# A change to a kernel

A Trainium2 kernel in Tile for eight cores. Each change is traced through the code before it is run; then its result is given, and at the end why.

## The inputs

From the reference program:

~~~python
D_MODEL = 1024
BATCH = 1
SEQ = 512
DEPTH = 2
CHUNK = 64
LEFT_CHUNKS = 8
BAND = LEFT_CHUNKS + 1
N_HEADS = 16
HEAD_DIM = D_MODEL // N_HEADS
D_ATT = N_HEADS * HEAD_DIM
REL_CLIP = 128
N_REL = 2 * REL_CLIP + 1
D_RNN = ((4 * D_MODEL // 3 + 127) // 128) * 128
RNN_BLOCKS = 16
RNN_BLOCK_DIM = D_RNN // RNN_BLOCKS
CONV_WIDTH = 4
LRU_C = 8.0
D_FF = ((8 * D_MODEL // 3 + 127) // 128) * 128
EPS = 1e-6
IN_SPLITS = (D_RNN, 2 * D_RNN, 2 * D_RNN + D_ATT, 2 * D_RNN + 2 * D_ATT,
             2 * D_RNN + 3 * D_ATT, 2 * D_RNN + 3 * D_ATT + D_MODEL)
D_IN = 2 * D_RNN + 3 * D_ATT + 2 * D_MODEL
kernel_name = "hybrid_rglru_chunkattn_macaron"
~~~

The reference program's inputs, by name, type and shape, before any split over the cores:

~~~text
x: bfloat16 [1, 512, 1024]
norm_ffn1: bfloat16 [2, 1024]
ffn1_w_gate: bfloat16 [2, 1024, 2816]
ffn1_w_up: bfloat16 [2, 1024, 2816]
ffn1_w_down: bfloat16 [2, 2816, 1024]
norm_mix: bfloat16 [2, 1024]
w_in: bfloat16 [2, 1024, 7936]
gate_bias: bfloat16 [2, 2048]
conv_w: bfloat16 [2, 4, 1408]
conv_b: bfloat16 [2, 1408]
rg_w_a: bfloat16 [2, 16, 88, 88]
rg_b_a: bfloat16 [2, 1408]
rg_w_x: bfloat16 [2, 16, 88, 88]
rg_b_x: bfloat16 [2, 1408]
rg_lambda: bfloat16 [2, 1408]
w_up_a: bfloat16 [2, 1408, 1024]
q_gain: bfloat16 [2, 64]
k_gain: bfloat16 [2, 64]
rel_table: bfloat16 [2, 16, 257]
w_up_b: bfloat16 [2, 1024, 1024]
w_out: bfloat16 [2, 1024, 1024]
norm_ffn2: bfloat16 [2, 1024]
ffn2_w_gate: bfloat16 [2, 1024, 2816]
ffn2_w_up: bfloat16 [2, 1024, 2816]
ffn2_w_down: bfloat16 [2, 2816, 1024]
~~~

## The kernel

This version passes the check below.

~~~python
import contextlib
import concourse.bass as bass
from concourse import mybir
BF = mybir.dt.bfloat16
F32 = mybir.dt.float32
HF = mybir.dt.float16
XS = 0.0625
PRIORITY = {}
ALU = mybir.AluOpType
AF = mybir.ActivationFunctionType
AX = mybir.AxisListType
CORES = ("core_a", "core_b", "hbm")
L = 2
S = 512
H = 256
D = 1024
EPS = 1e-6
FFT = (8, 8, 6)
FFB = (0, 8, 16)
def input_shard_spec():
    last3 = (None, None, CORES)
    last2 = (None, CORES)
    return {
        "ffn1_w_gate": last3, "ffn1_w_up": last3, "ffn1_w_down": last3,
        "ffn2_w_gate": last3, "ffn2_w_up": last3, "ffn2_w_down": last3,
        "norm_mix": last2, "norm_ffn2": last2,
        "conv_w": last3, "conv_b": last2,
        "rg_w_a": (None, CORES, None, None), "rg_w_x": (None, CORES, None, None),
        "rg_b_a": last2, "rg_b_x": last2, "rg_lambda": last2,
        "w_up_a": last3, "w_up_b": last3, "w_out": last3,
        "rel_table": (None, CORES, None),
    }
def kernel(tc, ins, outs):
    nc = tc.nc
    with contextlib.ExitStack() as st:
        Kernel(tc, nc, st, ins, outs[0]).run()
class Kernel:
    def __init__(self, tc, nc, st, ins, out):
        self.tc, self.nc, self.ins, self.out = tc, nc, ins, out
        self.V, self.A, self.G, self.P, self.Y = nc.vector, nc.scalar, nc.gpsimd, nc.tensor, nc.sync
        self.c = st.enter_context(tc.sbuf_pool(name="const", bufs=1))
        self.w = st.enter_context(tc.sbuf_pool(name="work", bufs=2))
        psum = st.enter_context(tc.psum_pool(name="ps", bufs=1))
        self.banks = [(0.0, psum.tile([128, 512], F32, name=f"bank{i}")) for i in range(8)]
        self.tasks, self.loads, self.lastmm = [], [], None
        self.reset_model()
        c = self.c.tile
        self.hx = c([128, 8, S], HF, name="hx")
        self.hn = c([128, 8, S], HF, name="hn")
        self.aall = c([128, 22, S], HF, name="aall")
        self.zall = c([128, 11, S], HF, name="zall")
        self.oall = c([128, 2, 8, H], HF, name="oall")
        self.mall = c([128, 8, S], HF, name="mall")
        self.ssall = c([128, 2, 8, 2], F32, name="ssall")
        self.cc = st.enter_context(tc.collective(
            replica_groups=[list(range(8))],
            shared_outs=[self.hx[:], self.aall[:], self.zall[:], self.oall[:], self.mall[:], self.ssall[:]],
            sems=72,
        ))
        self.nsem = 0
    def spawn(self, gen, cls, hh):
        name = gen.__name__
        self.tasks.append(dict(gen=gen, lab=name, lab2=f"{name}{self.layer[hh]}{hh}", cls=cls, hh=hh, ready=self.t, ev=None, kind="N", n=len(self.tasks)))
    def pri(self, t):
        return PRIORITY.get(t["lab"], 0.0) + PRIORITY.get(t["lab2"], 0.0)
    def fire(self, ev, t=None):
        self.events[ev] = self.t if t is None else t
    def loop(self):
        while self.tasks:
            best = None
            for t in self.tasks:
                if t["ev"] is not None:
                    if t["ev"] not in self.events:
                        continue
                    t["ready"], t["ev"] = max(t["ready"], self.events[t["ev"]]), None
                start = max(t["ready"], self.clk["pe"] - 0.05) if t["kind"] == "P" else t["ready"]
                key = (start + self.pri(t), t["cls"], self.prog[t["hh"]], t["n"])
                if best is None or key < best[0]:
                    best = (key, t)
            if best is None:
                raise RuntimeError(f"waiting for {[t['ev'] for t in self.tasks]}")
            t = best[1]
            key = (max(t["ready"], self.clk["pe"] - 0.05) if t["kind"] == "P" else t["ready"],)
            self.pump(key[0])
            if t["kind"] == "P" and key[0] - self.clk["pe"] > 1.0 and min(x[0] for x in self.banks) < self.clk["pe"]:
                self.t = 0.0
                p = self.bank()
                for _ in range(int((key[0] - self.clk["pe"] - 0.2) * 0.5 / 0.33)):
                    self.columns(384, self.clk["pe"])
                    self.nc.tensor.matmul(p[:, 0:384], self.zero[:, 0:128], self.zero[:], start=True, stop=True)
                self.banks.append((self.clk["pe"], p))
            self.t, self.task = t["ready"], t
            pe0 = self.clk["pe"]
            try:
                r = next(t["gen"])
            except StopIteration:
                self.tasks.remove(t)
                continue
            if self.clk["pe"] > pe0:
                self.prog[t["hh"]] += self.work
                self.work = 0.0
            t["kind"], t["ev"] = r if isinstance(r, tuple) else (r, None)
            t["ready"] = self.t
    def pump(self, now):
        while self.loads and (self.loads[0][3] is None or self.loads[0][3] in self.events):
            if self.clk["dma"] > now + max(self.depth + PRIORITY.get(self.span, 0.0), 0.3) or now < self.lastload + 0.6:
                return
            self.lastload = now
            x = self.loads.pop(0)
            if x[0] == ("mixv", 0):
                self.span = "depth1"
            if x[0] == ("gu", 0, 2):
                self.depth, self.span = 1.5, "depth2"
            if x[0] == ("mixq", 1):
                self.span = "depth3"
            self.clk["dma"] = max(self.clk["dma"], now + 1.5) + x[2]
            x[1](self.lastmm if now > 18.0 else None)
            self.loaded[x[0]] = self.clk["dma"] + 1.5
    def need(self, tag):
        while any(x[0] == tag for x in self.loads):
            x = self.loads.pop(0)
            self.clk["dma"] = max(self.clk["dma"], self.t + 1.5) + x[2]
            x[1](None)
            self.loaded[x[0]] = self.clk["dma"] + 1.5
        self.t = max(self.t, self.loaded.get(tag, 0.0))
    def op(self, eng, dur, t=None):
        start = max(self.clk[eng], (self.t if t is None else t) + 0.13)
        self.clk[eng] = self.t = start + dur
        return self.t
    def bank(self):
        n = min(range(len(self.banks)), key=lambda i: self.banks[i][0])
        t, p = self.banks.pop(n)
        self.t = max(self.t, t)
        return p
    def free(self, p):
        self.banks.append((self.t + 0.1, p))
    def bcast(self, parts, acquire, t=None):
        sem = self.cc.sems[self.nsem]
        self.nsem += 1
        inc = 0
        nbytes = 0
        for out, in_, pat, sizes in parts:
            inc += self.cc.remote_dma_broadcast_einops(out, in_, remote_sem=sem, repeat=pat, sizes=sizes)
            n = 8
            for d in in_.shape:
                n *= d
            nbytes += n * mybir.dt.size(in_.dtype)
        self.cc.wait_inc(sem, inc, acquire=[acquire])
        t = self.t if t is None else t
        self.clk["pool"] = max(self.clk["pool"], t + 0.1) + 0.05 * len(parts)
        self.clk["dma"] = max(self.clk["dma"], self.clk["pool"] + 0.4) + nbytes / 360e3
        return self.clk["dma"] + 0.25
    def mm(self, out, lhsT, rhs, start, stop):
        self.lastmm = self.nc.tensor.matmul(out, lhsT, rhs, start=start, stop=stop)
        self.columns(rhs.shape[-1], self.t)
        return self.lastmm
    def columns(self, n, t):
        start = max(self.clk["pe"], t + 0.1)
        k = int((start + 8.72) / 3.4133)
        busy = self.ticks.get(k - 1, 0) >= 3060
        d = n / (1200 if not busy else 2400 if self.ticks.get(k - 2, 0) < 3060 else 1950)
        self.ticks[k] = self.ticks.get(k, 0) + n
        self.clk["pe"] = start + d
        self.work += d
    def pe_done(self):
        self.t = self.clk["pe"] + 0.06
    @staticmethod
    def free_size(ap):
        n = 1
        for d in ap.shape[1:]:
            n *= d
        return n
    def act(self, out, in_, func, bias=0.0, scale=1.0, accum_out=None, t=None, table=0.0):
        kw = {} if accum_out is None else dict(accum_out=accum_out)
        i = self.lastact = self.nc.scalar.activation(out=out, in_=in_, func=func, bias=bias, scale=scale, **kw)
        ptr = not isinstance(bias, float) or not isinstance(scale, float)
        self.op("act", table + 0.06 + self.free_size(out) * 0.83e-3 + 0.09 * ptr + 0.09 * (accum_out is not None), t)
        return i
    def vcost(self, out, rate, t):
        self.op("dve", 0.065 + self.free_size(out) * 1.05e-3 / rate, t)
    def stt(self, out, in0, scalar, in1, op0, op1, t=None):
        self.vcost(out, 1, t)
        return self.V.scalar_tensor_tensor(out=out, in0=in0, scalar=scalar, in1=in1, op0=op0, op1=op1)
    def tt(self, out, in0, in1, op, rate=1, t=None):
        self.vcost(out, rate, t)
        return self.V.tensor_tensor(out=out, in0=in0, in1=in1, op=op)
    def ts(self, out, in0, scalar1, scalar2, op0, op1=None, rate=2, t=None):
        self.vcost(out, rate, t)
        kw = {} if op1 is None else dict(op1=op1)
        return self.V.tensor_scalar(out=out, in0=in0, scalar1=scalar1, scalar2=scalar2, op0=op0, **kw)
    def cp(self, out, in_, rate=1, t=None):
        self.vcost(out, rate, t)
        return self.V.tensor_copy(out, in_)
    def gtt(self, out, in0, in1, op, t=None):
        self.op("pool", 0.255 + self.free_size(out) * 1.665e-3, t)
        return self.G.tensor_tensor(out=out, in0=in0, in1=in1, op=op)
    def square(self, opt, out, in_, rate):
        opt = PRIORITY.get(opt, 0)
        if opt == 1:
            self.gtt(out, in_, in_, ALU.mult)
        elif opt == 2:
            self.tt(out, in_, in_, ALU.mult, rate=rate)
        else:
            self.act(out, in_, AF.Square)
    def pow(self, out, in_):
        self.op("pool", 0.4 + 0.155 * self.free_size(out))
        return self.G.tensor_tensor(out=out, in0=in_, in1=self.mh[:, 0:self.free_size(out)], op=ALU.pow)
    def reset_model(self):
        self.clk = dict(pe=0.0, dve=0.0, act=0.0, pool=0.0, dma=0.0)
        self.t, self.work, self.lastload = 0.0, 0.0, 0.0
        self.ticks = {}
        self.events, self.loaded = {}, {}
        self.prog = [0.0, 5.0]
        self.layer = [0, 0]
        self.depth, self.span = 3.0, "depth0"
    def setup(self):
        c, ins, Y, A, G, V = self.c.tile, self.ins, self.Y, self.A, self.G, self.V
        xv = ins["x"][0].rearrange("(a p) d -> p a d", p=128)
        self.alloc_weights()
        self.xt = self.spare[:, 0:4096].rearrange("p (a d) -> p a d", a=4)
        wg, wu, wd = self.W[0, 1]
        g8 = c([8, 128], BF, name="g8")
        Y.dma_start(out=g8[:], in_=ins["norm_ffn1"][0].rearrange("(k p) -> k p", p=128))
        A.dma_start(out=self.xt[:, 0], in_=xv[:, 0])
        Y.dma_start(out=self.xt[:, 1], in_=xv[:, 1])
        A.dma_start(out=wg, in_=ins["ffn1_w_gate"][0].rearrange("(k p) c -> p k c", p=128))
        Y.dma_start(out=wu, in_=ins["ffn1_w_up"][0].rearrange("(k p) c -> p k c", p=128))
        Y.dma_start(out=self.xt[:, 2:4], in_=xv[:, 2:4])
        self.nc.scalar.preload_act_table_set("exp_and_others")
        ident = self.ident = c([128, 128], BF, name="ident")
        flip = self.flip = c([128, 128], BF, name="flip")
        for t, base, step in ((ident, 0, -1), (flip, -127, 1)):
            G.memset(t[:], 0.0)
            G.affine_select(out=t[:], in_=t[:], compare_op=ALU.not_equal, fill=1.0, base=base,
                            pattern=[[step, 128]], channel_multiplier=1)
        self.zero = c([128, 384], BF, name="zero")
        V.memset(self.zero[:], 0.0)
        self.ones = c([128, 1], BF, name="ones")
        V.memset(self.ones[:], 1.0)
        self.hsel = c([128, 2], BF, name="hsel")
        V.memset(self.hsel[:], 0.0)
        V.memset(self.hsel[0:64, 0:1], 1.0)
        V.memset(self.hsel[64:128, 1:2], 1.0)
        self.mh = c([128, 8], F32, name="mh")
        V.memset(self.mh[:], -0.5)
        self.r128 = c([32, 128], BF, name="r128")
        V.memset(self.r128[:], 0.0)
        V.memset(self.pad, 0.0)
        self.g0 = c([128, 8], F32, name="g0")
        p = self.bank()
        pb = p[:].bitcast(BF)
        self.P.transpose(pb[:, 0:8], g8[:], ident[0:8, 0:8])
        V.tensor_scalar(out=self.g0[:], in0=pb[:, 0:8], scalar1=XS, scalar2=None, op0=ALU.mult)
        self.free(p)
        self.xbuf = c([88, 2, 3 + S], HF, name="xbuf")
        self.cw = c([88, L, 4, 2, 88], BF, name="cw")
        V.memset(self.xbuf[:, :, 0:3], 0.0)
        self.hr = c([88, 2, S], F32, name="hr")
        self.kT = c([128, S], HF, name="kT")
        self.vt = c([128, 4, 128], HF, name="vt")
        self.xT = c([128, S], F32, name="xT")
        self.xo = c([128, 4, 128], BF, name="xo")
        self.r88 = c([32, 88], BF, name="r88")
        self.rq = c([4, 64], BF, name="rq")
        self.rt = c([4, 257], BF, name="rt")
        self.junk = self.spare2[:, 1024:2048]
    def load_early(self):
        ins, G, r128 = self.ins, self.G, self.r128
        G.dma_start(out=r128[17:19], in_=ins["norm_mix"][:, :])
        G.dma_start(out=r128[19:21], in_=ins["norm_ffn2"][:, :])
        G.dma_start(out=self.rt[:], in_=ins["rel_table"][:, :, :].rearrange("l h n -> (l h) n"))
        rq = self.rq
        G.dma_start(out=rq[0:2], in_=ins["q_gain"][:, :])
        G.dma_start(out=rq[2:4], in_=ins["k_gain"][:, :])
        G.dma_start(out=self.r88[0:16], in_=ins["conv_w"][:, :, :].rearrange("l j (b p) -> (l j b) p", p=88))
        self.pid = self.Y.partition_id()
        self.apid = self.A.partition_id()
    def load_params(self):
        ins, Y, G = self.ins, self.Y, self.G
        r88, r128 = self.r88, self.r128
        pid = self.pid
        Y.dma_start(out=r128[16:17], in_=ins["norm_ffn1"][1:2, bass.ds(pid * 128, 128)])
        Y.dma_start(out=r128[21:25], in_=ins["gate_bias"][:, :].rearrange("l (g d) -> (l g) d", g=2)[:, bass.ds(pid * 128, 128)])
        for n, k in enumerate(("conv_b", "rg_b_a", "rg_b_x", "rg_lambda")):
            (Y if n else G).dma_start(out=r88[16 + 4 * n:20 + 4 * n], in_=ins[k][:, :].rearrange("l (b p) -> (l b) p", p=88))
    def params(self):
        c, V, ident = self.c.tile, self.V, self.ident
        p = self.bank()
        pb = p[:].bitcast(BF)
        for a in range(4):
            self.P.transpose(pb[:, 128 * a:128 * a + 128], self.xo[:, a, :], ident[:])
        self.P.transpose(pb[:88, 512:544], self.r88[:], ident[0:32, 0:32])
        self.P.transpose(pb[:, 544:576], self.r128[:], ident[0:32, 0:32])
        for h in range(2):
            self.P.transpose(pb[64 * h:64 * h + 64, 576:580], self.rq[:], ident[0:4, 0:4])
        V.tensor_copy(self.xT[:], pb[:, 0:512])
        self.p88 = c([88, 32], F32, name="p88")
        V.tensor_copy(self.p88[:], pb[:88, 512:544])
        self.p128 = c([128, 36], F32, name="p128")
        V.tensor_copy(self.p128[:], pb[:, 544:580])
        self.free(p)
        self.gb = c([128, 4], F32, name="gb")
        V.tensor_scalar(out=self.gb[:], in0=self.p128[:, 21:25], scalar1=0.5, scalar2=None, op0=ALU.mult)
        self.qg = c([128, 2], F32, name="qg")
        V.tensor_scalar(out=self.qg[:], in0=self.p128[:, 32:34], scalar1=0.125, scalar2=None, op0=ALU.mult)
        self.rb = c([88, 8], F32, name="rb")
        V.tensor_scalar(out=self.rb[:], in0=self.p88[:, 20:28], scalar1=0.5, scalar2=None, op0=ALU.mult)
    def decays(self):
        c, V = self.c.tile, self.V
        lam = self.p88[:, 28:32]
        t1, t2, t3 = (c([88, 4], F32, name=f"sp{i}") for i in range(3))
        self.c1 = c([88, 4], F32, name="c1")
        self.c2 = c([88, 4], F32, name="c2")
        self.stt(t1[:], lam, -1.0, lam, ALU.mult, ALU.min)
        self.act(t2[:], t1[:], AF.Exp)
        self.act(t3[:], t2[:], AF.Ln, bias=1.0, table=1.3)
        self.op("act", 1.3)
        yield "N"
        V.tensor_scalar(out=t1[:], in0=lam, scalar1=-1.0, scalar2=0.0, op0=ALU.mult, op1=ALU.max)
        V.tensor_tensor(out=t2[:], in0=t1[:], in1=t3[:], op=ALU.add)
        V.tensor_scalar(out=self.c1[:], in0=t2[:], scalar1=-4.0, scalar2=None, op0=ALU.mult)
        V.tensor_scalar(out=self.c2[:], in0=t2[:], scalar1=-8.0, scalar2=None, op0=ALU.mult)
    def setup_bias(self):
        c, V, G = self.c.tile, self.V, self.G
        rt = self.rt
        ext = c([4, 384], BF, name="ext")
        V.tensor_copy(ext[:, 0:128], rt[:, 256:257].to_broadcast([4, 128]))
        V.tensor_copy(ext[:, 128:383], rt[:, 255:0:-1])
        V.memset(ext[:, 383:384], 0.0)
        dram = self.nc.dram_tensor("rel_ext", [4, 384], BF, kind="Internal")
        self.Y.dma_start(out=dram[:, :], in_=ext[:])
        self.rel_ext = dram
    def load_toep(self):
        dram = self.rel_ext
        self.toep = self.spare2[:, 0:1024].rearrange("p (n c) -> p n c", n=4)
        for n in range(4):
            self.Y.dma_start(out=self.toep[:, n, :], in_=bass.AP(tensor=dram, offset=n * 384, ap=[[1, 128], [1, 256]]))
        self.bias = self.c.tile([128, 4, 4, 128], BF, name="bias")
    def bias_tiles(self, n):
        V = self.V
        p = self.bank()
        self.mm(p[:, 0:256], self.flip[:], self.toep[:, n, :], True, True)
        V.tensor_copy(self.bias[:, n, 2:4, :], p[:, 0:256].rearrange("p (a b) -> p a b", a=2))
        V.tensor_copy(self.bias[:, n, 0:2, :], p[:, 0:1].unsqueeze(2).to_broadcast([128, 2, 128]))
        V.memset(self.bias[0:64, n, 3, 64:128], -1e30)
        self.free(p)
    def alloc_weights(self):
        c = self.c.tile
        self.W = {}
        for f in (1, 2):
            gu = c([128, 2, 8, 352], BF, name=f"wgu{f}")
            ws = (gu[:, 0], gu[:, 1], c([128, 22, 128], BF, name=f"wd{f}"))
            self.spare = gu[:].rearrange("p a k c -> p (a k c)")
            self.spare2 = ws[2][:].rearrange("p s c -> p (s c)")
            for l in range(L):
                self.W[l, f] = ws
        mx = dict(
            a=c([128, 8, 2, 120], BF, name="wab"), c=c([128, 8, 128], BF, name="wc"),
            q=c([128, 8, 5, 128], BF, name="wq"),
            ua=c([128, 11, 128], BF, name="ua"), ub=c([128, 8, 128], BF, name="ub"),
            o=c([128, 8, 128], BF, name="wo"),
            ra=c([88, 2, 88], BF, name="ra"), rx=c([88, 2, 88], BF, name="rx"))
        for l in range(L):
            self.W[l, "m"] = mx
        self.pad = mx["a"][:, :, :, 88:96]
    def q(self, tag, out, in_, cost, gate=None):
        def emit(after):
            d = self.Y.dma_start(out=out, in_=in_())
            if after is not None:
                self.tc.add_manual_dep(d.ins, after.ins.name, mybir.DependencyInfo(mybir.DependencyClass.Sync, mybir.DependencyReason.DATA), reason="pace")
        self.loads.append((tag, emit, cost, gate))
    def q_gu(self, l, f, gate=None):
        wg, wu, _ = self.W[l, f]
        for k in (0, 4):
            for w, n in ((wg, "gate"), (wu, "up")):
                self.q(("gu", l, f), w[:, k:k + 4], lambda k=k, n=n: self.ins[f"ffn{f}_w_{n}"][l].rearrange("(k p) c -> p k c", p=128)[:, k:k + 4], 1.1, gate)
    def q_down(self, l, f, gate=None):
        wd = self.W[l, f][2]
        for F, B, t in zip(FFT, FFB, range(3)):
            def src(F=F, t=t):
                v = self.ins[f"ffn{f}_w_down"][l].rearrange("(r c) n -> r c n", c=352)[:, 128 * t:128 * t + 16 * F, :]
                return v.rearrange("r (q f) n -> r q f n", q=16)
            self.q(("down", l, f), wd[:, B:B + F, :], src, 0.75, gate)
    def q_mix(self, l, gate=None):
        w, ins = self.W[l, "m"], self.ins
        wi = lambda: ins["w_in"][l].rearrange("(k p) c -> p k c", p=128)
        col = lambda mul, base, n: (lambda: wi()[:, :, bass.ds(self.pid * mul + base, n)])
        g = f"free:in:{gate}" if gate is not None else None
        for n in range(2):
            self.q(("mixq", l), w["q"][:, :, n, :], col(128, 2816 + 1024 * n, 128), 1.45, g)
        for b in range(2):
            self.q(("mixa", l), w["a"][:, :, b, 0:88], col(176, 88 * b, 88), 1.0, g)
            self.q(("mixa", l), w["a"][:, :, b, 96:120], col(176, 1408 + 88 * b + 64, 24), 0.45, g)
        self.q(("mixv", l), w["q"][:, :, 2, :], col(128, 2816 + 2048, 128), 1.45, g)
        for b in range(2):
            self.q(("mixc", l), w["c"][:, :, 64 * b:64 * b + 64], col(176, 1408 + 88 * b, 64), 0.73, g)
        for n in (3, 4):
            self.q(("mixg", l), w["q"][:, :, n, :], col(128, 2816 + 1024 * n, 128), 1.45, g)
        g = f"free:mix:{gate}" if gate is not None else None
        self.q(("rg", l), w["ra"][:], lambda: ins["rg_w_a"][l].rearrange("b i j -> i b j"), 0.17, g)
        self.q(("rg", l), w["rx"][:], lambda: ins["rg_w_x"][l].rearrange("b i j -> i b j"), 0.17, g)
        for b in range(2):
            self.q(("up", l), w["ua"][64 * b:64 * b + 64],
                   lambda b=b: ins["w_up_a"][l].rearrange("(r b q s) c -> b r q s c", r=8, b=2, q=8)[b], 0.55, g)
        self.q(("up", l), w["ub"][:], lambda: ins["w_up_b"][l].rearrange("(p s) c -> p s c", s=8), 0.8, g)
        self.q(("up", l), w["o"][:], lambda: ins["w_out"][l].rearrange("(p s) c -> p s c", s=8), 0.8, g)
    def start(self, hh):
        xt = self.xt
        ss = self.w.tile([128, 2], F32, name="ss0")
        def squares():
            for j in range(2):
                yield ("N", f"x{2 * hh + j}")
                self.act(self.junk, xt[:, 2 * hh + j], AF.Square, accum_out=ss[:, j:j + 1])
            yield "N"
            yield from self.rnorm(0, 1, hh, ss)
        self.spawn(squares(), 0, hh)
        for a in (2 * hh, 2 * hh + 1):
            yield ("P", f"x{a}")
            p = self.bank()
            pb = p[:].bitcast(BF).rearrange("p (k t) -> p k t", k=8)
            for k in range(8):
                self.P.transpose(pb[:, k, :], xt[:, a, 128 * k:128 * k + 128], self.ident[:])
            self.op("pe", 0.5)
            yield "N"
            self.tt(self.hx[:, :, 128 * a:128 * a + 128], pb, self.g0[:].unsqueeze(2).to_broadcast([128, 8, 128]), ALU.mult)
            self.free(p)
        self.fire(f"hx:0:1:{hh}")
    def rnorm(self, l, f, hh, tot=None):
        key = f"{l}:{f}:{hh}"
        T = slice(H * hh, H * hh + H)
        e = self.w.tile([128, 2], F32, name="e", bufs=4)
        if tot is None:
            yield ("N", f"ss:{key}")
            tot = self.w.tile([128, 2], F32, name="tot")
            self.V.tensor_reduce(out=tot[:], in_=self.ssall[:, hh].rearrange("p r t -> p t r"), op=ALU.add, axis=AX.X)
            self.op("dve", 0.085)
        self.ts(e[:], tot[:], 1.0 / D, EPS, ALU.mult, ALU.add)
        r = self.w.tile([128, 2], HF, name="r")
        self.pow(r[:], e[:])
        self.e[l, f, hh] = e
        yield "P"
        p = self.bank()
        for j in range(2):
            self.mm(p[:, 128 * j:128 * j + 128], r[:, j:j + 1].to_broadcast([128, 128]), self.ident[:], True, True)
        self.pe_done()
        yield "N"
        R = self.R[hh] = self.w.tile([128, H], HF, name=f"R{hh}")
        self.act(R[:], p[:, 0:H], AF.Copy, scale=1.0 / XS)
        self.free(p)
        self.fire(f"R:{key}")
        yield ("N", f"hx:{key}")
        for c in range(4):
            self.tt(self.hn[:, 2 * c:2 * c + 2, T], self.hx[:, 2 * c:2 * c + 2, T],
                    R[:].unsqueeze(1).to_broadcast([128, 2, H]), ALU.mult, rate=2)
            if c == 1:
                ready = self.t + 0.15
        self.fire(f"hn:{key}", ready)
    def gu(self, l, f, hh):
        wg, wu, _ = self.W[l, f]
        key = f"{l}:{f}:{hh}"
        T = slice(H * hh, H * hh + H)
        wt = self.w.tile
        yield ("P", f"hx:{key}")
        self.need(("gu", l, f))
        first = (l, f, hh) == (0, 1, 0)
        for t in range(3):
            F, B = FFT[t], FFB[t]
            m = 16 * F
            raw = t == 0 and not self.soon(f"hn:{key}")
            src = self.hx if raw else self.hn
            if first and t == 1:
                continue
            p = self.bank()
            for i, w in enumerate((wg, wu)):
                if first and t == 0:
                    yield ("P", ("g0", "u0")[i])
                    p1 = p1 if i else self.bank()
                    for k in range(8):
                        self.mm(p[:m, H * i:H * i + H], w[:, k, 0:m], src[:, k, T], k == 0, k == 7)
                    if i:
                        self.pe_done()
                        self.spawn(self.gu_evac(l, f, hh, 0, p, raw), 0, hh)
                    yield "P"
                    for k in range(8):
                        self.mm(p1[:, H * i:H * i + H], w[:, k, m:2 * m], src[:, k, T], k == 0, k == 7)
                    continue
                for k in range(8):
                    self.mm(p[:m, H * i:H * i + H], w[:, k, 128 * t:128 * t + m], src[:, k, T], k == 0, k == 7)
                if i == 0:
                    yield "P"
            self.pe_done()
            if first and t == 0:
                self.spawn(self.gu_evac(l, f, hh, 1, p1, raw), 0, hh)
            else:
                self.spawn(self.gu_evac(l, f, hh, t, p, raw), 0, hh)
            if t == 0:
                yield ("P", f"hn:{key}")
            elif t == 1:
                yield "P"
        if hh == 1:
            self.fire(f"free:gu:{l}:{f}")
    def soon(self, ev):
        return ev in self.events and self.events[ev] < max(self.t, self.clk["pe"]) + 0.2
    def gu_evac(self, l, f, hh, t, p, raw):
        key = f"{l}:{f}:{hh}"
        T = slice(H * hh, H * hh + H)
        wt = self.w.tile
        F, B = FFT[t], FFB[t]
        m = 16 * F
        if raw:
            yield ("N", f"R:{key}")
            g = wt([128, 2, H], F32, name="gr")
            for i in range(2):
                self.tt(g[:m, i], p[:m, H * i:H * i + H], self.R[hh][:m], ALU.mult)
            gate, up = g[:m, 0], g[:m, 1]
        else:
            yield "N"
            gate, up = p[:m, 0:H], p[:m, H:2 * H]
        th = wt([128, H], F32, name="th")
        self.act(th[:m], gate, AF.Tanh, scale=0.5)
        yield "N"
        s = wt([128, H], F32, name="sg")
        self.stt(s[:m], th[:m], 1.0, gate, ALU.add, ALU.mult)
        a = wt([128, H], HF, name="aown", bufs=4)
        self.stt(a[:m], s[:m], 0.125, up, ALU.mult, ALU.mult)
        self.free(p)
        yield "N"
        self.fire(f"a{t}:{key}", self.bcast([(self.aall[:, B:B + F, T], a[:m], "R (q f) t -> S (R q) f t", dict(q=16, f=F))],
                                            self.aall[:, B:B + F, T]))
    def down(self, l, f, hh, nxt):
        wd = self.W[l, f][2]
        key = f"{l}:{f}:{hh}"
        T = slice(H * hh, H * hh + H)
        yield ("P", f"a0:{key}")
        self.need(("down", l, f))
        if nxt is None:
            yield from self.last(l, f, hh)
            return
        p = self.bank()
        for t in range(3):
            if t:
                yield ("P", f"a{t}:{key}")
            for s in range(FFB[t], FFB[t] + FFT[t]):
                self.mm(p[:, 0:H], wd[:, s, :], self.aall[:, s, T], s == 0, s == 21)
        self.pe_done()
        if hh == 1:
            self.fire(f"free:down:{l}:{f}")
        yield "N"
        yield from self.post(hh, p, 2.0, nxt)
    def split_x(self, hh):
        T = slice(H * hh, H * hh + H)
        x = self.xT[:, T]
        hi, lo = (self.w.tile([128, H], BF, name=n) for n in ("xhi", "xlo"))
        self.ts(hi[:], x, 0.5, None, ALU.mult)
        self.stt(lo[:], x, 0.5, hi[:], ALU.mult, ALU.subtract)
        self.s["x", hh] = hi, lo
    def last(self, l, f, hh):
        wd = self.W[l, f][2]
        key = f"{l}:{f}:{hh}"
        ps = [self.bank() for _ in range(2)]
        toks = [slice(H * hh + 128 * j, H * hh + 128 * j + 128) for j in range(2)]
        for j in range(2):
            for n, x in enumerate(self.s["x", hh]):
                self.mm(ps[j][:, 0:128], x[:, 128 * j:128 * j + 128], self.ident[:], n == 0, False)
        for t in range(3):
            if t:
                yield ("P", f"a{t}:{key}")
            for j in range(2):
                for s in range(FFB[t], FFB[t] + FFT[t]):
                    self.mm(ps[j][:, 0:128], self.aall[:, s, toks[j]], wd[:, s, :], False, s == 21)
                if t == 2:
                    self.pe_done()
                    self.spawn(self.store(ps[j], toks[j], hh, j), 0, hh)
                    if j == 0:
                        yield "P"
    def store(self, p, tok, hh, j):
        yield "N"
        xs = self.w.tile([128, 128], BF, name="xs")
        if j:
            self.ts(xs[:], p[:, 0:128], 2.0, None, ALU.mult, rate=1)
        else:
            self.act(xs[:], p[:, 0:128], AF.Copy, scale=2.0)
        self.free(p)
        dst = self.oall[:].bitcast(BF)[:, hh].rearrange("p s t -> p (s t)")[:, 1024 * j:1024 * j + 1024].rearrange("p (r d) -> p r d", r=8)
        self.bcast([(dst, xs[:], "R p d -> S p R d", None)], dst)
        (self.A if j and hh else self.Y).dma_start(out=self.out[0, tok, :], in_=dst.rearrange("p r d -> p (r d)"))
    def post(self, hh, p, scale, nxt):
        l, f, gcol = nxt
        key = f"{l}:{f}:{hh}"
        T = slice(H * hh, H * hh + H)
        x = self.xT[:, T]
        self.stt(x, p[:, 0:H], scale, x, ALU.mult, ALU.add)
        self.free(p)
        t0 = self.t
        xg = self.w.tile([128, H], HF, name="xg")
        self.ts(xg[:], x, self.p128[:, gcol:gcol + 1], XS, ALU.mult, ALU.mult, rate=1.5)
        self.fire(f"hx:{key}", self.bcast([(self.hx[:, :, T], xg[:], "R p t -> S p R t", None)], self.hx[:, :, T]))
        sq = self.w.tile([128, H], BF, name="sq")
        self.act(sq[:], x, AF.Square, t=t0)
        yield "P"
        q = self.bank()
        for j in range(2):
            self.mm(q[:, j:j + 1], sq[:, 128 * j:128 * j + 128], self.ones[:], True, True)
        self.pe_done()
        yield "N"
        ss = self.w.tile([128, 2], F32, name="ss")
        self.cp(ss[:], q[:, 0:2])
        self.free(q)
        self.fire(f"ss:{key}", self.bcast([(self.ssall[:, hh], ss[:], "R p t -> S p R t", None)], self.ssall[:, hh]) + 0.1)
        yield "N"
        if (l, f) == (L - 1, 2):
            self.split_x(hh)
    def mixin(self, l, hh):
        w = self.W[l, "m"]
        key = f"{l}:m:{hh}"
        T = slice(H * hh, H * hh + H)
        s = self.s[l, hh] = {}
        yield ("P", f"hx:{key}")
        self.need(("mixq", l))
        pqk = s["pqk"] = self.bank()
        for n in range(2):
            for k in range(8):
                self.mm(pqk[:, H * n:H * n + H], w["q"][:, k, n, :], self.hx[:, k, T], k == 0, k == 7)
            if n == 0:
                yield "P"
        self.pe_done()
        self.spawn(self.qknorm(l, hh), 0, hh)
        yield "P"
        pab = self.bank()
        self.need(("mixa", l))
        y = s["y"] = self.w.tile([88, 2, H], HF, name="y")
        raw = not self.soon(f"hn:{key}")
        src = self.hx if raw else self.hn
        for b in range(2):
            for k in range(8):
                self.mm(pab[:120, H * b:H * b + H], w["a"][:, k, b, :], src[:, k, T], k == 0, k == 7)
            if b == 0:
                yield "P"
        self.pe_done()
        def evac_ab():
            if not raw:
                yield "N"
                self.act(self.xbuf[:, :, 3 + H * hh:3 + H * hh + H], pab[0:88, :].rearrange("p (b t) -> p b t", b=2), AF.Copy)
                for b in range(2):
                    self.fire(f"xr{b}:{key}")
                yield "N"
                self.act(y[64:88], pab[96:120, :].rearrange("p (b t) -> p b t", b=2), AF.Copy)
                self.free(pab)
                return
            yield ("N", f"R:{key}")
            for b in range(2):
                self.tt(self.xbuf[:, b, 3 + H * hh:3 + H * hh + H], pab[0:88, H * b:H * b + H], self.R[hh][0:88], ALU.mult)
                self.fire(f"xr{b}:{key}")
            yield "N"
            for b in range(2):
                self.tt(y[64:88, b], pab[96:120, H * b:H * b + H], self.R[hh][96:120], ALU.mult)
            self.free(pab)
        self.spawn(evac_ab(), 0, hh)
        yield ("P", f"hn:{key}")
        proj = lambda out, lhs: [self.mm(out, lhs(k), self.hn[:, k, T], k == 0, k == 7) for k in range(8)]
        pv = self.bank()
        self.need(("mixv", l))
        for j in range(2):
            o = pv[:, 128 * j:128 * j + 128]
            for k in range(8):
                self.mm(o, self.hn[:, k, H * hh + 128 * j:H * hh + 128 * j + 128], w["q"][:, k, 2, :], k == 0, k == 7)
        self.pe_done()
        def evac_v():
            self.act(self.vt[:, 2 * hh:2 * hh + 2, :], pv[:, 0:H].rearrange("p (a d) -> p a d", a=2), AF.Copy)
            self.free(pv)
            self.fire(f"v:{key}")
            yield "N"
        self.spawn(evac_v(), 0, hh)
        yield "P"
        pc = self.bank()
        self.need(("mixc", l))
        proj(pc[:, 0:H], lambda k: w["c"][:, k, :])
        self.pe_done()
        def evac_c():
            t0 = self.t
            for b in range(2):
                self.act(y[0:64, b, :], pc[64 * b:64 * b + 64, 0:H], AF.Copy, t=t0)
            self.free(pc)
            self.fire(f"y:{key}")
            yield "N"
        self.spawn(evac_c(), 0, hh)
        yield "P"
        pg = self.bank()
        self.need(("mixg", l))
        for g in range(2):
            proj(pg[:, H * g:H * g + H], lambda k: w["q"][:, k, 3 + g, :])
            if g == 0:
                yield "P"
        self.pe_done()
        if hh == 1:
            self.fire(f"free:in:{l}")
        yield "N"
        gt = s["g"] = self.w.tile([128, 2, H], F32, name="gt")
        t0 = self.t
        for g in range(2):
            self.act(gt[:, g, :], pg[:, H * g:H * g + H], AF.Tanh, bias=self.gb[:, 2 * l + g:2 * l + g + 1], scale=0.5, t=t0)
        self.free(pg)
    def qknorm(self, l, hh):
        s = self.s[l, hh]
        key = f"{l}:m:{hh}"
        T = slice(H * hh, H * hh + H)
        pqk = s["pqk"]
        sq = self.w.tile([128, 2 * H], BF, name="sqqk")
        self.act(sq[:], pqk[:], AF.Square)
        t1 = self.t
        qs = self.w.tile([128, 2 * H], F32, name="qs")
        self.act(qs[:], pqk[:], AF.Copy, t=t1)
        self.free(pqk)
        self.t = t1
        yield "P"
        q8 = self.bank()
        for j in range(4):
            self.mm(q8[:, 2 * j:2 * j + 2], sq[:, 128 * j:128 * j + 128], self.hsel[:], True, True)
        self.pe_done()
        yield ("N", f"R:{key}")
        e2 = self.w.tile([128, 2], F32, name="e2")
        self.ts(e2[:], self.e[l, "m", hh][:], EPS * XS * XS, None, ALU.mult)
        v8 = self.w.tile([128, 8], F32, name="v8")
        for n in range(2):
            self.stt(v8[:, 4 * n:4 * n + 4].rearrange("p (j h) -> p j h", j=2), q8[:, 4 * n:4 * n + 4].rearrange("p (j h) -> p j h", j=2),
                     1.0 / 64, e2[:].unsqueeze(2).to_broadcast([128, 2, 2]), ALU.mult, ALU.add)
        self.free(q8)
        hi = self.w.tile([128, 8], HF, name="r8h")
        self.pow(hi[:], v8[:])
        yield "P"
        p = self.bank()
        for j in range(4):
            for h in range(2):
                o = p[64 * h:64 * h + 64, 128 * j:128 * j + 128]
                c = 2 * j + h
                self.mm(o, hi[:, c:c + 1].to_broadcast([128, 64]), self.ident[:], True, True)
        self.pe_done()
        yield "N"
        qn = s["q"] = self.w.tile([128, H], HF, name="qn")
        self.stt(qn[:], qs[:, 0:H], self.qg[:, l:l + 1], p[:, 0:H], ALU.mult, ALU.mult)
        self.stt(self.kT[:, T], qs[:, H:2 * H], self.p128[:, 34 + l:35 + l], p[:, H:2 * H], ALU.mult, ALU.mult)
        self.free(p)
        self.fire(f"qk:{key}")
    def rnn(self, l, hh):
        key = f"{l}:m:{hh}"
        T0 = H * hh
        T = slice(T0, T0 + H)
        wt = self.w.tile
        w, V = self.W[l, "m"], self.V
        t = {n: wt([88, 2, H], HF if n == "xc" else F32, name=n) for n in ("xc", "thr", "thi", "ra2", "ys")}
        xc, a, a2, u, ys, gy = (t[n] for n in ("xc", "thr", "ra2", "thi", "ys", "ys"))
        def block(b):
            i = 2 * l + b
            yield ("P", f"cw{l}")
            yield ("P", f"xr{b}:{key}")
            p = self.bank()
            for j in range(4):
                self.mm(p[:88, 0:H], self.cw[:, l, j, b], self.xbuf[:, b, T0 + j:T0 + j + H], j == 0, j == 3)
            self.pe_done()
            yield "N"
            yield ("N", "decays")
            self.act(xc[:, b, :], p[:88, 0:H], AF.Identity, bias=self.p88[:, 16 + i:17 + i])
            self.free(p)
            yield "P"
            self.need(("rg", l))
            p = self.bank()
            self.mm(p[:88, 0:H], w["ra"][:, b, :], xc[:, b, :], True, True)
            self.mm(p[:88, H:2 * H], w["rx"][:, b, :], xc[:, b, :], True, True)
            self.pe_done()
            yield "N"
            self.act(t["thr"][:, b, :], p[:88, 0:H], AF.Tanh, bias=self.rb[:, i:i + 1], scale=0.5)
            t1 = self.t
            self.act(t["thi"][:, b, :], p[:88, H:2 * H], AF.Tanh, bias=self.rb[:, 4 + i:5 + i], scale=0.5)
            self.free(p)
            yield "N"
            if PRIORITY.get(f"opt_a{l}{hh}", 0):
                self.act(a[:, b, :], t["thr"][:, b, :], AF.Exp, bias=self.c1[:, i:i + 1], scale=self.c1[:, i:i + 1], t=t1)
                yield "N"
                self.square(f"opt_a{l}{hh}", a2[:, b, :], a[:, b, :], 1)
                self.fire(f"e{b}:{key}")
            else:
                self.act(a2[:, b, :], t["thr"][:, b, :], AF.Exp, bias=self.c2[:, i:i + 1], scale=self.c2[:, i:i + 1], t=t1)
                t1 = self.t
                self.act(a[:, b, :], t["thr"][:, b, :], AF.Exp, bias=self.c1[:, i:i + 1], scale=self.c1[:, i:i + 1], t=t1)
                self.fire(f"e{b}:{key}", t1)
            yield "N"
            self.stt(u[:, b], t["thi"][:, b], 1.0, xc[:, b], ALU.add, ALU.mult)
        for b in range(2):
            self.spawn(block(b), 0, hh)
        def gelu():
            yield ("N", f"y:{key}")
            y = self.s[l, hh]["y"]
            K = 0.044715
            self.square(f"opt_gelu{l}{hh}", ys[:], y[:], 2)
            yield "N"
            self.stt(ys[:], ys[:], 1.0 / K, y[:], ALU.add, ALU.mult)
            yield "N"
            self.act(ys[:], ys[:], AF.Tanh, scale=K * 0.7978845608028654)
            yield "N"
            self.stt(gy[:], ys[:], 1.0, y[:], ALU.add, ALU.mult)
            self.fire(f"gy:{key}")
        self.spawn(gelu(), 0, hh)
        yield ("N", f"e0:{key}")
        yield ("N", f"e1:{key}")
        self.act(a2[:], a2[:], AF.Sqrt, bias=1.0, scale=-1.0, table=1.3)
        self.clk["act"] += 1.3
        yield ("N", f"hr:{l}") if hh else "N"
        z = wt([88, 2, H], HF, name="z", bufs=1)
        for b in range(2):
            self.tt(u[:, b], u[:, b], a2[:, b], ALU.mult)
            yield "N"
            init = 0.0 if hh == 0 else self.hr[:, b, T0 - 1:T0]
            V.tensor_tensor_scan(out=self.hr[:, b, T], data0=a[:, b, :], data1=u[:, b, :], initial=init, op0=ALU.mult, op1=ALU.add)
            self.op("dve", 0.58)
            yield "N"
        if hh == 0:
            self.fire(f"hr:{l}")
        yield ("N", f"gy:{key}")
        self.tt(z[:], gy[:], self.hr[:, :, T], ALU.mult)
        yield "N"
        self.fire(f"z:{key}", self.bcast([(self.zall[64 * b:64 * b + 64, :, T], z[:, b, :], "R (q s) t -> S (R q) s t", dict(q=8, s=11))
                                          for b in range(2)], self.zall[:, :, T]))
    def attn(self, l, hh):
        key = f"{l}:m:{hh}"
        for h in range(hh + 1):
            yield ("P", f"qk:{l}:m:{h}")
        s = self.s[l, hh]
        s["po"] = self.bank()
        s["left"] = 4
        for i in (2 * hh, 2 * hh + 1):
            for h in range(2):
                self.spawn(self.unit(l, hh, i, h), 0, hh)
                self.tasks[-1]["kind"] = "P"
    def unit(self, l, hh, i, h):
        s = self.s[l, hh]
        key = f"{l}:m:{hh}"
        wt = self.w.tile
        n = 128 * (i + 1)
        c0 = 128 * (i - 2 * hh)
        qc = slice(c0, c0 + 128)
        hs = slice(64 * h, 64 * h + 64)
        po = s["po"]
        p = self.bank()
        self.mm(p[:, 0:n], s["q"][hs, qc], self.kT[hs, 0:n], True, True)
        self.pe_done()
        yield ("N", f"bias{2 * l + h}")
        mx = wt([128, 1], F32, name="mx", bufs=4)
        self.V.tensor_tensor_reduce(out=p[:, 0:n], in0=p[:, 0:n],
                                    in1=self.bias[:, 2 * l + h, 3 - i:4, :].rearrange("p a b -> p (a b)"),
                                    scale=-1.0, scalar=3.0e38, op0=ALU.add, op1=ALU.min, accum_out=mx[:])
        self.vcost(p[:, 0:n], 1, None)
        yield "N"
        pe = wt([128, 512], HF, name="pe", bufs=4)
        sm = wt([128, 1], F32, name="sm", bufs=4)
        self.act(pe[:, 0:n], p[:, 0:n], AF.Exp, bias=mx[:], scale=-1.0, accum_out=sm[:])
        self.free(p)
        yield "N"
        ri = wt([128, 1], F32, name="ri", bufs=4)
        self.V.reciprocal(out=ri[:], in_=sm[:])
        self.op("dve", 0.075)
        dg = wt([128, 128], HF, name="dga", bufs=4)
        self.ts(dg[:], self.ident[:], ri[:], None, ALU.mult, rate=1.4)
        yield ("P", f"v:{key}")
        p = self.bank()
        for j in range(i + 1):
            self.mm(p[:, 128 * j:128 * j + 128], pe[:, 128 * j:128 * j + 128], dg[:], True, True)
        self.pe_done()
        yield "N"
        pS = wt([128, 512], HF, name="pS", bufs=4)
        if h and not PRIORITY.get(f"opt_s{l}{hh}", 0) or PRIORITY.get(f"opt_s{l}{hh}", 0) == 2:
            self.cp(pS[:, 0:n], p[:, 0:n])
        else:
            self.act(pS[:, 0:n], p[:, 0:n], AF.Copy)
        self.free(p)
        yield "P"
        for j in range(i + 1):
            self.mm(po[hs, qc], self.vt[:, j, hs], pS[:, 128 * j:128 * j + 128], j == 0, j == i)
        self.pe_done()
        s["left"] -= 1
        if not s["left"]:
            yield "N"
            T = slice(H * hh, H * hh + H)
            o = wt([128, H], HF, name="o")
            self.act(o[:], po[:, 0:H], AF.Copy)
            self.free(po)
            yield "N"
            self.fire(f"o:{key}", self.bcast([(self.oall[:, hh], o[:], "R (q s) t -> S (R q) s t", dict(q=16, s=8))], self.oall[:, hh]))
    def up(self, l, hh):
        w = self.W[l, "m"]
        key = f"{l}:m:{hh}"
        T = slice(H * hh, H * hh + H)
        wt = self.w.tile
        yield ("P", f"o:{key}")
        s = self.s[l, hh]
        self.need(("up", l))
        g = s["g"]
        p = self.bank()
        for r in range(8):
            self.mm(p[:, 0:H], w["ub"][:, r, :], self.oall[:, hh, r], r == 0, r == 7)
        self.pe_done()
        yield "N"
        t2 = wt([128, H], F32, name="t2")
        self.stt(t2[:], g[:, 1, :], 1.0, p[:, 0:H], ALU.add, ALU.mult)
        self.free(p)
        yield ("P", f"z:{key}")
        p = self.bank()
        for r in range(11):
            self.mm(p[:, 0:H], w["ua"][:, r, :], self.zall[:, r, T], r == 0, r == 10)
        self.pe_done()
        yield "N"
        t1 = wt([128, H], F32, name="t1", bufs=1)
        self.stt(t1[:], g[:, 0, :], 1.0, p[:, 0:H], ALU.add, ALU.mult)
        self.free(p)
        m = wt([128, H], HF, name="m")
        self.stt(m[:], t1[:], 0.25, t2[:], ALU.mult, ALU.add)
        self.fire(f"m:{key}", self.bcast([(self.mall[:, :, T], m[:], "R (q s) t -> S (R q) s t", dict(q=16, s=8))], self.mall[:, :, T]))
        yield ("P", f"m:{key}")
        p = self.bank()
        for r in range(8):
            self.mm(p[:, 0:H], w["o"][:, r, :], self.mall[:, r, T], r == 0, r == 7)
        self.pe_done()
        if hh == 1:
            self.fire(f"free:mix:{l}")
        yield "N"
        yield from self.post(hh, p, 0.5, (l, 2, 19 + l))
    def misc(self):
        self.spawn(self.bias_task(), 0, 0)
        yield ("N", "x3")
        yield "N"
        self.nc.scalar.activation(out=self.xo[:], in_=self.xt[:, :, bass.ds(self.apid * 128, 128)], func=AF.Copy)
        self.op("act", 0.5)
        yield ("P", "par")
        self.op("pe", 0.3)
        self.op("dve", 1.6)
        self.params()
        self.fire("params")
        yield "N"
        for l in range(L):
            self.tt(self.cw[:, l].rearrange("p j b c -> p (j b) c"), self.ident[0:88, 0:88].unsqueeze(1).to_broadcast([88, 8, 88]),
                    self.p88[:, 8 * l:8 * l + 8].unsqueeze(2).to_broadcast([88, 8, 88]), ALU.mult)
            self.fire(f"cw{l}")
            yield "N"
        yield ("N", "a2:0:1:1")
        yield from self.decays()
        self.op("dve", 0.4)
        self.fire("decays")
    def bias_task(self):
        yield ("N", "rel")
        self.setup_bias()
        self.op("dve", 0.5)
        self.t += 8
        yield "N"
        self.load_toep()
        self.t += 8
        for n in range(4):
            yield "P"
            self.bias_tiles(n)
            self.op("pe", 0.13)
            self.op("dve", 0.65)
            self.fire(f"bias{n}")
            self.t += 0.5
    def half(self, hh):
        def stage(name):
            self.task["lab"] = f"{name}{l}{hh}"
        for l in range(L):
            self.layer[hh] = l
            if l:
                self.spawn(self.rnorm(l, 1, hh), 0, hh)
            stage("gu1")
            yield from self.gu(l, 1, hh)
            yield ("P", "params")
            stage("down1")
            yield from self.down(l, 1, hh, (l, "m", 17 + l))
            self.spawn(self.rnorm(l, "m", hh), 0, hh)
            self.spawn(self.rnn(l, hh), 0, hh)
            self.spawn(self.attn(l, hh), 0, hh)
            stage("mixin")
            yield from self.mixin(l, hh)
            stage("up")
            yield from self.up(l, hh)
            self.spawn(self.rnorm(l, 2, hh), 0, hh)
            stage("gu2")
            yield from self.gu(l, 2, hh)
            stage("down2")
            yield from self.down(l, 2, hh, (1, 1, 16) if l == 0 else None)
    def run(self):
        self.s, self.e, self.R = {}, {}, {}
        self.setup()
        self.load_early()
        self.q_down(0, 1)
        self.q_mix(0)
        self.q_gu(0, 2)
        self.q_down(0, 2)
        self.q_gu(1, 1, "free:gu:0:1")
        self.q_down(1, 1, "free:down:0:1")
        self.q_mix(1, 0)
        self.q_gu(1, 2, "free:gu:0:2")
        self.q_down(1, 2, "free:down:0:2")
        self.reset_model()
        self.clk["dma"] = 9.1
        for _ in range(5):
            x = self.loads.pop(0)
            x[1](None)
            self.clk["dma"] += x[2]
            self.loaded[x[0]] = self.clk["dma"] + 1.5
        self.load_params()
        self.events.update({"x0": 4.3, "x1": 5.1, "x2": 10.0, "x3": 10.0, "par": 17.0, "rel": 12.0, "g0": 7.2, "u0": 9.35})
        self.loaded["gu", 0, 1] = 0.0
        self.spawn(self.start(0), 0, 0)
        self.spawn(self.half(0), 1, 0)
        self.spawn(self.start(1), 0, 1)
        self.spawn(self.half(1), 1, 1)
        self.spawn(self.misc(), 0, 0)
        with self.tc.manual_schedule():
            self.loop()
        print("model", {k: round(v, 1) for k, v in self.clk.items()})
~~~

## The check

Each version is built for the chip and then run in the instruction-level simulator with its race detector on. The run must end, and the outputs must be finite and agree with the reference within bounds. A version can fail by a data race, a semaphore race, a deadlock, NaN or inf, wrong values, a read of memory that it has not written, or a refusal by the build. The simulator fills memory that was never written with NaN and refuses most reads of bytes that still belong to an earlier tile. Tile gives a tile its slot at its first write; tiles of one tag take their slots in the order in which the code first writes them, while other ready work may be reordered; a deadlock over slots is found when the kernel is built. The race detector takes semaphore waits and drains, with what follows from them, as order. Queue order serves between TensorE's matmuls and transposes, except in the row-tile case below; on another engine it does not order a compute instruction's write after an earlier compute instruction's read, whatever the distance. It also counts as data races, when nothing orders them, two engines on one PSUM bank and 32-partition quadrant, reads included; two matmuls from different row tiles of one tiling mode into one bank and quadrant; and two Pool instructions in which different Q7 cores both read or both write the same 16 partitions, the cores being counted from each operand's start partition. A wait on an engine's compute instruction covers its earlier compute instructions. Most reads of SBUF or PSUM bytes last written under another tensor's name are refused, padding included.

## Change 1, to the kernel above

~~~diff
--- before.py
+++ after.py
@@ -5,7 +5,7 @@
 F32 = mybir.dt.float32
 HF = mybir.dt.float16
 XS = 0.0625
-PRIORITY = {}
+PRIORITY = {'attn': -0.2, 'attn00': -4.6, 'attn01': 2.1, 'attn11': -0.1, 'block01': 1.2, 'depth1': -1.5, 'down110': -0.4, 'down201': -0.3, 'down210': 0.6, 'down211': 3.2, 'evac_ab01': 2.1, 'evac_ab11': -3.0, 'evac_c': -1.9, 'evac_c00': 2.4, 'evac_c11': 0.4, 'evac_v': 0.4, 'evac_v00': -0.9, 'evac_v01': -1.5, 'evac_v10': 1.5, 'gates': 1.6, 'gelu00': -1.4, 'gelu10': 0.3, 'gu101': 0.1, 'gu200': 0.8, 'gu201': -0.5, 'gu_evac00': -0.8, 'mixin01': 0.5, 'opt_a00': 2, 'opt_a10': 1, 'opt_a11': 1, 'opt_gelu01': 1, 'opt_gelu10': 2, 'opt_gelu11': 2, 'opt_s00': 2, 'opt_s11': 2, 'qknorm00': -0.1, 'qknorm11': -0.3, 'rnn': 0.7, 'rnn01': -0.6, 'rnn10': -0.9, 'rnn11': -1.6, 'rnorm11': -0.4, 'store00': -4.4, 'store01': -1.5, 'store11': 0.2, 'unit01': 0.4}
 ALU = mybir.AluOpType
 AF = mybir.ActivationFunctionType
 AX = mybir.AxisListType
~~~

### Trace

1. The diff has one hunk: the empty `PRIORITY` becomes a table of label offsets.
 - Plain labels (`attn00`, `evac_ab01`, `gu200`) only enter `pri`, so they alter the order in which generators emit code.
 - `depth1` alters the lookahead in `pump`.
 - `opt_a00`, `opt_a10`, `opt_a11`, `opt_gelu01/10/11`, `opt_s00` and `opt_s11` select engines.
 - `gates` matches no generator.
 - No shape, pool or semaphore count changes. Emission order reaches the eight banks and every work tag.

2. Are the new squares legal? `opt_a00` = 2 emits `tensor_tensor` on VectorE, F32 SBUF to F32 SBUF. `opt_a10` and `opt_a11` = 1 emit it on GpSimd. Operands are `a2[:, b, :]` and `a[:, b, :]`, both [88,256] in SBUF. GpSimd touches no PSUM here. `a` is written by the `Exp` just above, before the `yield` that precedes `square`. With scale c1, a² equals the exp with c2, since -8 is twice -4. Values hold.

3. Does GpSimd split partitions wrongly? Each operand of `gtt` starts at partition 0, as do those of `pow`, so core k serves 16k to 16k+15 throughout. The Trainium skill says consecutive Pool instructions do not synchronise the cores; here no core reads what another wrote.

4. `opt_s00` and `opt_s11` = 2: the condition `h and not ... or ... == 2` takes `self.cp` for both h. It reads fp32 PSUM and writes the HF tile `pS` in SBUF, which VectorE may do. The copy is before `self.free(p)`.

5. Can a weight load be emitted before the last use of the old weights? `pump` stops at an unmet gate, but `need` ignores gates. `gu(1,1,0)` would have to run before half 1 ends `gu(0,1,1)`, a whole layer behind. Conversely, `free:` events fire from hh 1 only; half 1's `rnn` waits for `hr:{l}` from half 0, which keeps half 0's scan in front. Offsets of up to 4.8 µs do not span a layer. `depth1` gives max(3.0-1.5, 0.3) = 1.5, only later loads.

6. Does accumulation mix? In `unit` the `po` loop has no `yield`, so a group of j = 0..i is whole before another group clears the bits of that bank and quadrant. In `last`, the two groups use `ps[0]` and `ps[1]`, separate banks. QK matmuls of h = 0 and h = 1 use different row tiles but different `p` banks, and a bank is read before reuse.

7. Can `mx`, `pe`, `pS` (bufs=4) cycle? Attention of one half has four units, so at most four of each are held while `v` is awaited. Half 1's fifth tile comes after half 0's matmuls unless the halves overlap by a full attention stage. `y`, `gt` and `qn` have two slots for two halves.

8. Does `gelu` read a full `y`? It waits on `y:{key}`, fired by `evac_c`, which writes `y[0:64]`. `y[64:88]` is written by the second part of `evac_ab`, which fires only `xr`. No event orders that write before `gelu`; only the clock does.
 - For key 0:m:1, `evac_ab01` is +2.1 and `evac_c` is -1.9.
 - Call the end of the a/b matmuls T. The first part has key T+2.1, and the second about T+2.6+2.1 = T+4.7.
 - `mixin01` must still do v (16×128 = 2048 columns) and c (8×256 = 2048 columns), about 1.05 µs each at 1950 columns per µs, so an unshared TensorE gives y at about T+3.
 - Half 0's units, blocks and `up`, and the +0.5 on `mixin01`, are emitted between them and push y later, by one or two µs. The sum is not worked out here.

9. For the other keys: `evac_ab11` is -3.0 (early), `evac_c00` sums to +0.5 (late), and `evac_ab10` has no delay, so the write comes some 2 µs before `evac_c`. These close. Only 0:m:1 stays open; if it failed it would be a read of unwritten `y[64:88]` by the Pool square.

10. Does `bank()` run dry? Late evacuations such as `evac_ab01` keep `pab` longer, with `po` of two halves and some unit banks; eight are tight but each unit holds one at a time.

11. Weighing: engines, dtypes, gates and groups hold. The riskiest access is `gelu`'s read of `y[64:88]` at 0:m:1, where a margin of about a microsecond decides, and TensorE sharing with half 0 supports the safe order without any line closing it outright. The forecast leans narrowly to a pass, with an unwritten read as the alternative.

Verdict before the run: it passes the check (chance of passing: 57 in 100).

### Result

The version read memory that it had not written, or went out of bounds.

~~~text
concourse.bass_interp.WorkerFailure: Worker process crashed during simulation: 1 (exit code 1), 2 (exit code 1), 3 (exit code 1), 4 (exit code 1), 5 (exit code 1), 7 (exit code 1), 8 (exit code 1)
Worker 1 raised RuntimeError: Attempt to read data for sbuf tensor y_830 (id: 144) accessed memory that's partially uninitialized
(The other workers' errors are in this exception's `raised`, and on stderr.)
~~~

## Trying a fix

Step 8 found it: `y_830` is a `y` tile that `gelu` reads whole while only `evac_c` has filled its part, likely in key 0:m:1. An event after `y[64:88]` closes it. `xbuf` and `vt` of half 0 get the same kind of wait for half 1.

~~~diff
--- before.py
+++ after.py
@@ -646,4 +646,5 @@
                 yield "N"
                 self.act(y[64:88], pab[96:120, :].rearrange("p (b t) -> p b t", b=2), AF.Copy)
+                self.fire(f"yb:{key}")
                 self.free(pab)
                 return
@@ -655,4 +656,5 @@
             for b in range(2):
                 self.tt(y[64:88, b], pab[96:120, H * b:H * b + H], self.R[hh][96:120], ALU.mult)
+            self.fire(f"yb:{key}")
             self.free(pab)
         self.spawn(evac_ab(), 0, hh)
@@ -753,4 +755,6 @@
             i = 2 * l + b
             yield ("P", f"cw{l}")
+            if hh:
+                yield ("N", f"xr{b}:{l}:m:0")
             yield ("P", f"xr{b}:{key}")
             p = self.bank()
@@ -790,4 +794,5 @@
         def gelu():
             yield ("N", f"y:{key}")
+            yield ("N", f"yb:{key}")
             y = self.s[l, hh]["y"]
             K = 0.044715
@@ -861,4 +866,6 @@
         dg = wt([128, 128], HF, name="dga", bufs=4)
         self.ts(dg[:], self.ident[:], ri[:], None, ALU.mult, rate=1.4)
+        if hh:
+            yield ("N", f"v:{l}:m:0")
         yield ("P", f"v:{key}")
         p = self.bank()
~~~

Both branches of `evac_ab` fire `yb` after writing `y[64:88]`, and `gelu` waits for it and for `y`, so the read follows both writes. No evacuation waits on `gelu`, so the events form no cycle. The table stays whole, and no tile or semaphore is added. The remaining risk is an ordering fault elsewhere that the crash hid, since the reordered emission was never run to its end. Chance of passing: 77 in 100.

The patched version passed the check.

The pass confirms that the new event orders `gelu` behind both writers of `y`, and no other fault showed under this table with the added waits; the patched version was not run on a chip. The patch cures the fault and keeps the whole change. The waits for `xbuf` and `vt` guard against the same slip, but no run tested them alone, so the run does not tell whether the table needs them. It gives up the freedom to emit `gelu`, `block` and `unit` ahead of those writers.

## Why change 1 failed

The deciding rule is in the code: among the tasks whose event has been fired, `loop` emits the one with the lowest `start + self.pri(t)`, and Tile orders a read only behind writes already emitted. With the read emitted first, the write of `y[64:88]` merely waits behind it.

Before the change `PRIORITY` was empty, so only the modelled times kept the second part of `evac_ab` ahead of `gelu`.

By the code a chip would also be harmed: rows 64 to 87 of the gelu input would be old bytes, and they reach `z`. Not run.

The trace in hindsight. Step 8 found the fault, and step 11 then relied on "a margin of about a microsecond" that no line guarantees. Step 8's own figures, y at T+4 to T+5 against a write at T+4.7, gave no such margin. An open read with no event should have weighed more.

The estimate was also wrong. "The second about T+2.6+2.1" adds the offset twice: `pri` enters only the key, and `self.t = t["ready"]` restores the undelayed time. The +0.5 on `mixin01` likewise enters only the key, so it pushes y later only where it lets other work be emitted first. Without the wait for R and without queueing, the second key is about T+0.6+2.1 = T+2.7. On the raw path it counts from R where that is later, and engine backlog moves it later; replaying the model clocks was needed.

Step 9 closed the other keys too easily. It left out `gelu00` at -1.4, which makes the 0:m:0 lag 1.4. For 0:m:1 the trace's reason that half 0 pushes y later ignored that the same tasks also load the engines that `evac_ab` uses.

The message names the tile `y_830` but neither the half nor the engine, so 0:m:1 and its Pool square remain inferred; the missing event is the same for every key.

To carry over. When a change alters emission priorities in a kernel that orders code by a time model, list each tile with several writers and check that the reader's event covers every writer. Where one writer fires no event, replay the keys, or count the order as unprotected.
